# A change to a kernel

A Trainium2 kernel in raw Bass. Each change is traced through the code before it is run; then its result is given, and at the end why.

## The inputs

From the reference program:

~~~python
D_MODEL = 1024
BATCH = 1
SEQ = 256
DEPTH = 1
D_MIX = D_MODEL
MLSTM_WIDTH = D_MIX // 2
MLSTM_HEADS = 4
MLSTM_HEAD_DIM = MLSTM_WIDTH // MLSTM_HEADS
MLSTM_CHUNK = 64
CONV_WIDTH = 4
POOL_WIDTH = D_MIX - MLSTM_WIDTH
POOL_WINDOWS = (2, 4, 8, 16)
POOL_GROUPS = len(POOL_WINDOWS)
POOL_GROUP_DIM = POOL_WIDTH // POOL_GROUPS
N_IN = 4 * MLSTM_WIDTH + 2 * MLSTM_HEADS + POOL_WIDTH
N_EXPERTS = 32
TOP_K = 4
D_FF = D_MODEL
SWIGLU_LIMIT = 7.0
SWIGLU_ALPHA = 1.702
EXPERT_BLOCK = 128
EPS = 1e-5
FOX_HEADS = 8
FOX_HEAD_DIM = 128
FOX_WIDTH = FOX_HEADS * FOX_HEAD_DIM
FOX_BLOCK = 128
GDN_HEADS = 8
GDN_HEAD_K = 128
GDN_HEAD_V = 128
GDN_K_WIDTH = GDN_HEADS * GDN_HEAD_K
GDN_V_WIDTH = GDN_HEADS * GDN_HEAD_V
GDN_CONV = 4
GDN_CONV_CH = 2 * GDN_K_WIDTH + GDN_V_WIDTH
GDN_CHUNK = 64
D_FF_2 = 2816
FFN_CONV = 3
EPS_2 = 1e-6
D_IN = sum(IN_SIZES)
_drawn_inputs = setup_inputs
def setup_inputs(seed=0):
    out = dict(first_inputs(seed))
    for name, value in second_inputs(seed + 1).items():
        if name != "x":
            out[name + "_2"] = value
    return out
def setup_inputs(seed=0):
    import zlib
    import numpy as np
    out = dict(_drawn_inputs(seed))
    spreads = {}
    factors = {'ig_b': 64.0, 'b_gate': 8.0, 'b_up': 8.0, 'b_down': 8.0, 'gdn_norm_2': 3.723}
    for name, (base, spread) in spreads.items():
        noise = np.random.default_rng([zlib.crc32(name.encode()), seed]).standard_normal(out[name].shape)
        drawn = base * np.exp(spread * noise) if base else spread * noise
        out[name] = __import__('jax').numpy.asarray(drawn.astype(out[name].dtype))
    for name, factor in factors.items():
        out[name] = (out[name] * factor).astype(out[name].dtype)
    return out
~~~

## The kernel

This version passes the check below. Parts that the changes do not touch are left out, as marked.

~~~python
from contextlib import ExitStack
import numpy as np
import concourse.bass as bass
from concourse import mybir
F32 = mybir.dt.float32
F32R = mybir.dt.float32r
I32 = mybir.dt.int32
U32 = mybir.dt.uint32
ALU = mybir.AluOpType
ACT = mybir.ActivationFunctionType
AX = mybir.AxisListType
P = 128
D = 1024
S = 256
NT = S // P
KC = D // P
# ... lines 17 to 25 left out
    def __init__(self, sem, tag, buf, first=0, slots=SLOTS):
# ... lines 27 to 39 left out
class Banks:
    def __init__(self, sem, tag, ps):
        self.ps = ps
# ... lines 43 to 53 left out
    def claim(self, pe, key):
        b, n = self.at[key]
        if n > 0:
            pe.wait_ge(self.free[b], n)
        return self.ps[:, b, :]
    def filled(self, last, key):
        last.then_inc(self.full[self.at[key][0]], 1)
    def take(self, eng, key):
        b, n = self.at[key]
        eng.wait_ge(self.full[b], n + 1)
        return self.ps[:, b, :]
    def release(self, last, key):
        last.then_inc(self.free[self.at[key][0]], 1)
    def moved(self, eng, key):
        b, n = self.at[key]
        eng.wait_ge(self.free[b], n + 1)
    def done(self, eng, key):
        self.take(eng, key)
class Units:
    BUFS = 4
    def __init__(self, sem, ring, banks, high, low):
        self.sem, self.ring, self.banks, self.high, self.low = sem, ring, banks, high, low
        self.units = []
# ... lines 77 to 91 left out
        return sum(self.units[w][3] is None for w in range(u + 1))
# ... lines 93 to 104 left out
    def ahead(self, eng, who, n):
        for u in range(self.emitted.get(who, 0), min(n + self.BUFS, len(self.units))):
            self.emitted[who] = u + 1
            g, _, q, _ = self.units[u]
            hi = self.buf(self.high, u).rearrange("p (c n) -> p c n", c=KC)
            lo = self.buf(self.low, u).rearrange("p (c n) -> p c n", c=KC)
            if who == "high":
                if u >= self.BUFS:
                    self.used(eng, u - self.BUFS)
                eng.wait_ge(self.ring.loaded[g % self.ring.slots], landed_c(g))
                eng.copy(hi, self.raw(u)).then_inc(self.sem("high_split"), 1)
            elif who == ("low0", "low1")[u % 2]:
                eng.wait_ge(self.sem("high_split"), u + 1)
                eng.tensor_tensor(lo, self.raw(u), hi.bitcast(F32), ALU.subtract).then_inc(self.sem(who + "_split"), 1)
    def ready(self, pe, u):
        pe.wait_ge(self.sem("low%d_split" % (u % 2)), u // 2 + 1)
    def freed(self, sp, g):
        for who in (0, 1):
            n = sum(w[0] <= g for w in self.units[who::2])
            sp.wait_ge(self.sem("low%d_split" % who), n)
class Chain:
    def __init__(self, eng, sem, n=0):
        self.eng, self.sem, self.n = eng, sem, n
# ... lines 128 to 131 left out
    def mark(self, ins):
        self.n += 1
        ins.then_inc(self.sem, 1)
    def wait(self):
        self.eng.wait_ge(self.sem, self.n)
def bcast(ap, n):
    return ap.unsqueeze(2).to_broadcast([ap.shape[0], ap.shape[1], n])
def build(nc, A, out):
    top = ExitStack()
    sems = {}
    def sem(name):
        if name not in sems:
            sems[name] = top.enter_context(nc.semaphore(name))
        return sems[name]
    def sb(name, shape, dt=F32, stack=None):
        return (stack or top).enter_context(nc.sbuf_tensor(name, shape, dt))
    with top:
        ps = top.enter_context(nc.psum_tensor("ps", [P, 8, 512], F32))
# ... lines 150 to 152 left out
        hT = sb("hT", [P, KC, S])
        ident = sb("ident", [P, P])
        tri = sb("tri", [P, P])
        ustrict = sb("ustrict", [P, P])
        ones = sb("ones", [P, 2 * P])
# ... lines 158 to 161 left out
        prm1 = sb("prm1", [P, P])
        prm2 = sb("prm2", [P, P])
# ... lines 164 to 179 left out
        banks = Banks(sem, "bankA", ps)
        k = Kit(nc, sem, ident, ones, stat, x, xn, hT)
# ... lines 182 to 188 left out
        high = sb("high", [P, Units.BUFS, D], F32R)
        low = sb("low", [P, Units.BUFS, D], F32R)
        hTh = sb("hTh", [P, KC, S], F32R)
        hTl = sb("hTl", [P, KC, S], F32R)
        units = Units(sem, ringC, banksC, high, low)
        plan_units(units)
        with ExitStack() as ce:
            yf = [sb("yf_" + w, [P, KC, S], F32R, ce) for w in ("high", "low")]
# ... lines 197 to 205 left out
class Kit:
    def __init__(self, nc, sem, ident, ones, stat, x, xn, hT):
        self.nc, self.sem, self.ident, self.ones, self.stat = nc, sem, ident, ones, stat
        self.x, self.xn, self.hT = x, xn, hT
# ... lines 210 to 222 left out
    def mean(self, v, chain, tag, c, r, eps):
# ... lines 224 to 226 left out
        v.tensor_scalar(c, c, 1.0 / D, eps, ALU.mult, ALU.add).then_inc(self.sem("norm_mean"), 1)
        v.wait_ge(self.sem("norm_root"), self.nth(tag))
    def squares(self, act, tag, n, junk, before=None):
# ... lines 230 to 238 left out
    def scale(self, v, chain, tag, n, eps, order=None):
# ... lines 240 to 248 left out
    def gained(self, v, chain, tag, n, eps, gain, out=None):
# ... lines 250 to 287 left out
        self.before = [ring.nth(EXPERT + s) for s in range(SLOTS)] + [0, 0]
# ... lines 289 to 301 left out
def load_half(sp, A, ring, m, h, e):
    g = EXPERT + 2 * m + h
# ... lines 304 to 327 stand in the diff
        env[n] for n in "prow1 prow2 prm1 prm2 slot iota_cap passes brow f8 e4 iota_e".split())
    pieces, extra = env["pieces"], env["extra"]
# ... lines 330 to 336 left out
    tok = sb("tok", [P, NT, 8])
# ... lines 338 to 378 left out
    with nc.Block() as block:
# ... lines 380 to 417 left out
        def _(act):
# ... lines 419 to 429 left out
            act.activation(rows[:, L, :], rows[:, E, :], ACT.Ln, bias=1.0).then_inc(sem("ln1p"), 1)
            act.wait_ge(sem("nm"), 1)
            act.activation(rows[:, EM, :], rows[:, NM, :], ACT.Exp).then_inc(sem("em"), 1)
# ... lines 433 to 438 left out
            for t in range(NT):
                act.activation(DT[:, t, :, t * P:], DT[:, t, :, t * P:], ACT.Exp).then_inc(sem("decay"), 1)
# ... lines 441 to 450 left out
            for g in range(4):
                if g % 2 == 0:
                    bank = banks.take(act, ("pool", g // 2))
                last = act.activation(yT[:, 4 + g, :], bank[:, (g % 2) * S:(g % 2 + 1) * S], ACT.Copy,
                                      scale=prm1[:, P1["pool_scale"] + g:P1["pool_scale"] + g + 1])
# ... lines 456 to 468 left out
        def _(g):
# ... lines 470 to 503 left out
            g.tensor_tensor(inv[:, :, :], inv[:, :, :], uT[:, :, :], ALU.subtract).then_inc(sem("pooled"), 1)
        @block.vector
        def _(v):
# ... lines 507 to 515 left out
            v.tensor_scalar(rows[:, FX, :], bank[0:4, S:2 * S], gb[:, 1:2], None, ALU.add).then_inc(sem("fx"), 1)
# ... lines 517 to 529 left out
            v.scalar_tensor_tensor(rows[:, NM, :], rows[:, M, :], -1.0, rows[:, B, :], ALU.mult, ALU.subtract)\
                .then_inc(sem("nm"), 1)
# ... lines 532 to 596 left out
            v.tensor_scalar(rs[:, :].unsqueeze(2), mv[:, :, 1:2], EPS1, None, ALU.add).then_inc(sem("hvar"), 1)
# ... lines 598 to 653 left out
            v.tensor_tensor(e4[:, :, :], e4[:, :, :], bcast(es[:, :], TOPK), ALU.mult).then_inc(sem("top_gates"), 1)
# ... lines 655 to 812 left out
def phase_b(nc, A, sem, sb, ring, banks, env):
    x, xn, ident, prm1, slot, gate, iota_cap, passes, brow, f8, e4, iota_e = (
# ... lines 815 to 830 left out
    banks.turn = T_
# ... lines 832 to 856 left out
    with nc.Block() as block:
# ... lines 858 to 888 left out
        def _(v):
# ... lines 890 to 894 left out
            def weights(q):
# ... lines 896 to 901 left out
                elif q:
                    v.tensor_tensor(gate[:, :, :], gate[:, :, :], tmp[:, :, :], ALU.add).then_inc(sem("gates_done"), 1)
# ... lines 904 to 912 left out
            def picks(e, p):
                for t in range(NT):
                    v.tensor_scalar(pick[:, t, :], iota_cap[:, 0, :], slot[:, t, bass.ds(e, 1)],
                                    pass0[:, bass.ds(p, 1)], ALU.subtract, ALU.is_equal).then_inc(sem("picks"), 1)
# ... lines 917 to 950 left out
            for t in range(NT):
                for h in range(2):
                    v.wait_ge(sem("experts_summed"), 2 * t + h + 1)
                    xs = x[:, t, h * 512:(h + 1) * 512]
                    v.tensor_tensor(xs, xs, total(t, h), ALU.add).then_inc(sem("residual_summed"), 1)
        @block.scalar
        def _(act):
# ... lines 958 to 960 left out
            with act.Fori(0, steps) as i:
                bank_moved(act, GATE, i)
                act.activation(sg[:, :], gt[:, :], ACT.Sigmoid, scale=1.702).then_inc(sem("sig"), 1)
# ... lines 964 to 1055 left out
HG = 4
LEVELS = 7
FQ, FK, FV, FF, GQ, GK, GV, GA, GZ, GATE_F, GATE_G = (
    0, 1024, 2048, 3072, 3080, 4104, 5128, 6152, 6168, 7192, 8216)
PIECES_C = [("w_in_2", c + 512 * hg) for hg in range(2)
# ... lines 1061 to 1065 left out
def load_c(sp, A, ring, g):
    name, c0 = PIECES_C[g]
# ... lines 1068 to 1082 left out
    for hg in range(2):
# ... lines 1084 to 1097 left out
UNITS_GROUP, UNITS_E, UNITS_OUT = 28, 56, 88
def product(pe, units, u, out, xh, xl, c, start, stop):
    wh = units.buf(units.high, u)[:, c * P:(c + 1) * P]
    wl = units.buf(units.low, u)[:, c * P:(c + 1) * P]
    pe.matmul(out, wh, xh, start=start, stop=False)
    pe.matmul(out, wh, xl, start=False, stop=False)
    return pe.matmul(out, wl, xh, start=False, stop=stop)
def columns(pe, units, banks, u, keys, xh, xl, before=None):
# ... lines 1106 to 1115 left out
def rows(pe, units, banks, u, keys, xh, xl, before=None):
    bank = [banks.claim(pe, key) for key in keys]
    for q in range(4):
# ... lines 1119 to 1121 left out
        for t in range(NT):
            for c in range(2):
                wh = units.buf(units.high, u + q)[:, c * 512:(c + 1) * 512]
                wl = units.buf(units.low, u + q)[:, c * 512:(c + 1) * 512]
                a = slice(t * P, (t + 1) * P)
                kc = 2 * q + c
                pe.matmul(bank[t], xh[:, kc, a], wh, start=kc == 0, stop=False)
                pe.matmul(bank[t], xh[:, kc, a], wl, start=False, stop=False)
                last = pe.matmul(bank[t], xl[:, kc, a], wh, start=False, stop=kc == KC - 1)
            if q == 3 and t == 0:
                banks.filled(last, keys[0])
# ... lines 1133 to 1139 left out
    n = min(4, FF_CHUNKS - 4 * j)
    ring.load(sp, DOWN0 + j, ring.slot(DOWN0 + j).rearrange("p (c n) -> p c n", c=4)[:, 0:n, :],
              A["w_down_2"][0][4 * j * P:(4 * j + n) * P, :].rearrange("(c p) n -> p c n", p=P))
# ... lines 1143 to 1151 stand in the diff
    temp = xn[0:8, :, :].rearrange("p t (a s) -> p (t a) s", s=S)
    TA, TB, TC, TD, TE, BEG, KD, TF = range(8)
    cols = sb("cols", [P, 6, 8])
    lm = sb("lm", [P, LEVELS, P])
    gT = sb("gT2", [P, 3, HG, S])
    fqk = hT[:, :, :].rearrange("p (a h) s -> p a h s", a=2)
    fv = sb("fv", [P, NT, 512])
    gz = sb("gz", [P, NT, 512])
    X = sb("X", [P, NT, HG, P])
    XT = sb("XT", [P, NT, HG, P])
    work = sb("work", [P, 2, NT, HG * P])
    ATm, T1 = work[:, 0], work[:, 1]
    AT = xn[:, 0, :].rearrange("p (t h n) -> p t h n", t=NT, h=HG)
    attnT = xn[:, 1, :].rearrange("p (t h n) -> p t h n", t=NT, h=HG)
# ... lines 1166 to 1174 stand in the diff
    o = gT[:, 1].rearrange("p h (t n) -> p t h n", t=NT)
    osum = sb("osum", [P, NT, HG])
    prob = work[:, :, :, :].rearrange("p a t n -> p (a t n)")[:, 0:HG * 384].rearrange("p (h n) -> p h n", h=HG)
    probT = hT[:, :, :].rearrange("p c s -> p (c s)")[:, 0:HG * 384].rearrange("p (h n) -> p h n", h=HG)
# ... lines 1179 to 1181 left out
    banks.plan(*[("nm", j) for j in range(4)], "rt", ("rw", 0), ("rw", 1))
    for hg in range(2):
        banks.plan(("gq", hg, 0), ("gq", hg, 1), *([("oT", 0, 0), ("oT", 0, 1)] if hg else []),
                   ("gk", hg, 0), ("gk", hg, 1), *([] if hg else ["cols"]),
                   ("gv", hg, 0), ("gv", hg, 1),
                   ("fq", hg, 0), ("fq", hg, 1), *[("ss", hg, j) for j in range(4)], *[("rb", hg, h) for h in range(HG)],
# ... lines 1188 to 1195 left out
        banks.plan(*[("lo", hg, h) for h in range(HG)], ("u0", hg), ("wT", hg), ("st", hg), ("o0", hg), ("u1", hg),
                   *[("pt", hg, h) for h in range(HG)], ("o1", hg), ("pv", hg, 0), ("pv", hg, 1))
    banks.plan(("gf", 0, 0), ("gf", 0, 1), ("oT", 1, 0), ("oT", 1, 1))
    def heads(bank):
        return bank.rearrange("p (h n) -> p h n", h=HG)
    flat = hT[:, :, :].rearrange("p (t c) n -> p t (c n)", t=NT)
# ... lines 1202 to 1211 stand in the diff
                for i in range(3):
# ... lines 1213 to 1218 stand in the diff
        @block.scalar
        def _(act):
            chain = Chain(act, sem("actC"))
            def ahead(n):
                units.ahead(act, "high", n)
            k.squares(act, "nf", 2, flat)
            for t in range(NT):
                act.wait_ge(sem("norm_scaled"), NT * (k.nth("nf") - 1) + t + 1)
                act.activation(work[:, t].rearrange("p t n -> p (t n)"), xn[:, t, :], ACT.Square, accum_out=stat[:, 12 + t:13 + t])\
# ... lines 1228 to 1251 stand in the diff
                    act.activation(yg[0][:, HG * hg + 2 * j:HG * hg + 2 * j + 2, :],
                                   bank.rearrange("p (h s) -> p h s", h=2), ACT.Copy, scale=prm2[:, 16:17])\
                        .then_inc(sem("yg_high"), 1)
            for hg in range(2):
                u0 = UNITS_GROUP * hg
                for w in range(3):
# ... lines 1258 to 1274 stand in the diff
                    last = act.activation(fqk[:, 0, 2 * j:2 * j + 2, :], bank.rearrange("p (h s) -> p h s", h=2),
                                          ACT.Copy, scale=float(P) ** -0.5)
                    banks.release(last, ("fq", hg, j))
                act.wait_ge(sem("consts2"), 1)
                for j in range(4):
                    bank = banks.take(act, ("ss", hg, j))
                    banks.release(act.activation(work[:, j // 2, j % 2, :], bank, ACT.Ln, bias=eps2[:, 0:1]),
                                  ("ss", hg, j))
                for j in range(4):
                    banks.moved(act, ("ss", hg, j))
                    act.activation(work[:, j // 2, j % 2, :], work[:, j // 2, j % 2, :], ACT.Exp, scale=-0.5)\
                        .then_inc(sem("ss_root"), 1)
                for h in range(HG):
                    act.wait_ge(sem("dlog"), 4 * hg + h + 1)
                    act.activation(attnT[:, :, h, :], attnT[:, :, h, :], ACT.Exp).then_inc(sem("dexp"), 1)
                    bank = banks.take(act, ("rb", hg, h))
                    act.activation(egb[:, h, :], bank[:, P:S], ACT.Exp).then_inc(sem("egb"), 1)
# ... lines 1292 to 1322 left out
                banks.release(act.activation(wTn[:, :, :], heads(bank), ACT.Copy, scale=-1.0), ("wT", hg))
                bank = banks.take(act, ("st", hg))
                banks.release(act.copy(state[:, :, :], heads(bank)), ("st", hg))
                bank = banks.take(act, ("u1", hg))
                banks.release(act.copy(u[:, 1], heads(bank)), ("u1", hg))
                for h in range(HG):
                    bank = banks.take(act, ("pt", hg, h))
                    banks.release(act.copy(probT[:, h, :], bank[:, 0:384]), ("pt", hg, h))
                for j in range(2):
                    bank = banks.take(act, ("pv", hg, j))
                    act.copy(yf[0][:, HG * hg + 2 * j:HG * hg + 2 * j + 2, :], bank.rearrange("p (h s) -> p h s", h=2))\
# ... lines 1334 to 1337 left out
                if hg:
                    ahead(UNITS_E + 2)
                    delta_high(1)
# ... lines 1341 to 1349 stand in the diff
                chain(g.memset(odd, -1.0))
                chain(g.affine_select(out=odd, in_=odd, compare_op=ALU.is_ge, fill=0.0, base=0,
                                      pattern=[[-2 * b, m], [0, b]], channel_multiplier=1))
                chain(g.affine_select(out=odd, in_=odd, compare_op=ALU.is_ge, fill=0.0, base=b - 1,
                                      pattern=[[2 * b, m], [0, b]], channel_multiplier=-1))
# ... lines 1355 to 1361 stand in the diff
                g.wait_ge(sem("kk"), 4 * hg + 4)
                for l in range(LEVELS):
                    if l == 1:
                        units.ahead(g, "low1", u0 + 24)
                    if l in (4, 5):
                        units.ahead(g, "low1", u0 + 24 + 2 * (l - 3))
# ... lines 1368 to 1381 left out
        def _(v):
# ... lines 1383 to 1389 left out
            v.wait_ge(sem("norm_squares"), k.squares_by("nm"))
            chain(v.tensor_tensor(c2, c2, r1, ALU.mult))
            chain(v.tensor_tensor(c2, c2, r1, ALU.mult))
            k.mean(v, chain, "nm", c2, r2, EPS2)
            chain(v.reciprocal(r2, c2))
# ... lines 1395 to 1425 stand in the diff
                    bank = banks.take(v, (name, hg, j))
                    for i in range(4):
                        for a in range(2):
                            ch = 8 * w + HG * hg + 2 * j + a
                            c = gT[:, w, 2 * j + a, :]
                            tap = prm2[:, 17 + 24 * (3 - i) + ch:18 + 24 * (3 - i) + ch]
                            if i == 0:
                                last = v.tensor_scalar(c, bank[:, a * S:(a + 1) * S], tap, None, ALU.mult)
                            else:
                                last = v.scalar_tensor_tensor(c[:, i:], bank[:, a * S:(a + 1) * S - i], tap, c[:, i:],
                                                              ALU.mult, ALU.add)
                            if i < 3:
                                chain.mark(last)
# ... lines 1439 to 1441 left out
            def delta_low(hg):
                for j in range(2):
                    bank = banks.take(v, ("oT", hg, j))
                    v.wait_ge(sem("yg_high"), 2 * hg + j + 1)
                    c = slice(HG * hg + 2 * j, HG * hg + 2 * j + 2)
                    last = v.scalar_tensor_tensor(yg[1][:, c, :], bank.rearrange("p (h s) -> p h s", h=2), prm2[:, 16:17],
                                                  yg[0][:, c, :].bitcast(F32), ALU.mult, ALU.subtract)
                    banks.release(last, ("oT", hg, j))
            for hg in range(2):
# ... lines 1451 to 1456 stand in the diff
                    last = v.tensor_copy(cols[:, :, :], bank[:, 0:48].rearrange("p (a h) -> p a h", a=6))
                    banks.release(last, "cols")
# ... lines 1459 to 1461 left out
                units.ahead(v, "low0", UNITS_GROUP * hg + 16)
                for h in range(HG):
                    bank = banks.take(v, ("rb", hg, h))
                    hh = HG * hg + h
                    for t in range(NT):
                        last = v.tensor_scalar(attnT[:, t, h, :], bank[:, t * P:(t + 1) * P], cols[:, t, hh:hh + 1], 0.0,
                                               ALU.subtract, ALU.min)
# ... lines 1469 to 1476 left out
                for h in range(HG):
                    v.wait_ge(sem("dexp"), 4 * hg + h + 1)
                    v.wait_ge(sem("egb"), 4 * hg + h + 1)
# ... lines 1480 to 1483 left out
                    v.tensor_tensor(egb[:, h, :], egb[:, h, :], gT[:, 0, h, P:S], ALU.mult).then_inc(sem("qdec"), 1)
# ... lines 1485 to 1502 left out
                for t in range(NT):
                    v.wait_ge(sem("ATm"), 2 * LEVELS * hg + t + 1)
                    v.tensor_tensor(XT[:, t], heads(ATm[:, t, :]), ident[:, :].unsqueeze(1).to_broadcast([P, HG, P]),
                                    ALU.add).then_inc(sem("x1T"), 1)
# ... lines 1507 to 1535 left out
                for t in range(NT):
# ... lines 1537 to 1540 left out
                    chain(v.tensor_reduce(osum[:, t, :], vb[:, t], AX.X, ALU.add))
                v.tensor_scalar(osum[:, :, :], osum[:, :, :], 1.0 / P, EPS2, ALU.mult, ALU.add).then_inc(sem("o_mean"), 1)
                v.wait_ge(sem("o_root"), hg + 1)
                chain(v.reciprocal(osum[:, :, :], osum[:, :, :]))
                for t in range(NT):
                    chain.mark(v.tensor_tensor(o[:, t], o[:, t], bcast(osum[:, t, :], P), ALU.mult))
# ... lines 1547 to 1553 left out
        def _(pe):
            def both_f(u, name, hg, before=None):
                columns(pe, units, banks, u, [(name, hg, j) for j in range(2)], hTh, hTl, before)
# ... lines 1557 to 1578 stand in the diff
                    bank = banks.claim(pe, ("oT", hg, j))
                    for i in range(2):
                        for t in range(NT):
                            last = pe.transpose(bank[:, i * S + t * P:i * S + (t + 1) * P], o[:, t, 2 * j + i, :], ident[:, :])
# ... lines 1583 to 1592 stand in the diff
                    for i, r in enumerate((rowp[:, GC, 0:P], rowp[:, GC, P:S], rowp[:, BETA, 0:P], rowp[:, BETA, P:S],
                                           temp[:, BEG, P:S], temp[:, KD, 0:P])):
                        last = pe.transpose(bank[:, 8 * i:8 * i + 8], r, ident[0:8, 0:8])
                    banks.filled(last, "cols")
                both_f(u0 + 8, "gv", hg)
                both_f(u0 + 12, "fq", hg)
                for j in range(4):
                    pe.wait_ge(sem("g_sq"), 4 * hg + j + 1)
                    bank = banks.claim(pe, ("ss", hg, j))
                    banks.filled(pe.matmul(bank, ones[:, 0:P], sq(j), start=True, stop=True), ("ss", hg, j))
                pe.wait_ge(sem("negc"), 1)
                for h in range(HG):
                    bank = banks.claim(pe, ("rb", hg, h))
                    pe.matmul(bank[:, 0:S], sel[:, HG * hg + h, :], rowp[:, GC, :], start=True, stop=True)
                    last = pe.matmul(bank[:, S:2 * S], sel[:, HG * hg + h, :], rowp[:, BETA, :], start=True, stop=True)
                    banks.filled(last, ("rb", hg, h))
                both_f(u0 + 16, "fk", hg)
# ... lines 1610 to 1715 left out
def phase_e(nc, A, sem, sb, ring, banks, k, env):
    x, hT, ident, prm2, prow1, prow2, units, hTh, hTl, yf, yg = (
# ... lines 1718 to 1730 left out
    with nc.Block() as block:
# ... lines 1732 to 1740 left out
        def _(act):
            for n in range(2):
                for i, (w, buf) in enumerate((("gf", sgf), ("gg", sgg))):
                    for j in range(2):
                        units.ahead(act, "high", UNITS_E + 16 * n + 8 * i + 2 * j + 2)
# ... lines 1746 to 1750 left out
                        banks.release(act.activation(buf[:, j, :], bank, ACT.Sigmoid), (w, n, j))
                    for j in range(2):
                        units.ahead(act, "high", UNITS_E + 16 * n + 8 * i + 4 + 2 * j + 2)
                        if w == "gg":
                            act.wait_ge(sem("mixed"), 2 * n + j + 1)
                            act.copy(flat(mix_high, n, j), part[:, j, :]).then_inc(sem("mix_high"), 1)
            units.ahead(act, "high", UNITS_OUT + 4)
            k.prepare(act)
            for n in range(2):
                for t in range(NT):
                    banks.moved(act, ("out", n, t))
                    k.squares_of(act, t, n, 0, junk)
# ... lines 1763 to 1769 stand in the diff
            units.ahead(g, "low1", 4 * UP0 + 3)
        @block.vector
        def _(v):
            def ahead(n):
                units.ahead(v, "low0", n)
            for n in range(2):
                u0 = UNITS_E + 16 * n
                for j in range(2):
                    ahead(u0 + 4 + 2 * j + 2)
# ... lines 1779 to 1783 left out
                for j in range(2):
                    ahead(u0 + 12 + 2 * j + 2)
# ... lines 1786 to 1790 left out
                    v.tensor_tensor(part[:, j, :], part[:, j, :], sgg[:, j, :], ALU.add).then_inc(sem("mixed"), 1)
                for j in range(2):
                    v.wait_ge(sem("mix_high"), 2 * n + j + 1)
                    v.tensor_tensor(flat(mix_low, n, j), part[:, j, :], flat(mix_high, n, j).bitcast(F32),
                                    ALU.subtract).then_inc(sem("mix_low"), 1)
            for n in range(2):
                for t in range(NT):
                    ahead(UNITS_OUT + 4 * n + 3 + t)
                    bank = banks.take(v, ("out", n, t))
                    xs = x[:, t, n * 512:(n + 1) * 512]
# ... lines 1801 to 1807 stand in the diff
            for n in range(2):
                u0 = UNITS_E + 16 * n
                for i, w in enumerate(("gf", "bf", "gg", "bg")):
                    if n == 0 and i == 0:
                        continue
                    xh, xl = ((hTh, hTl), yf, (hTh, hTl), yg)[i]
                    columns(pe, units, banks, u0 + 4 * i, [(w, n, j) for j in range(2)], xh, xl)
# ... lines 1815 to 1818 left out
            bank = banks.claim(pe, "taps")
            for h in range(2):
                n = 3 * FF_CHUNKS
                last = pe.transpose(bank[:, h * n:(h + 1) * n], (prow1, prow2)[h][0:n, :], ident[0:n, 0:n])
# ... lines 1823 to 1829 stand in the diff
    act_high = sb("act_high", [P, FF_CHUNKS, S], F32R)
    act_low = sb("act_low", [P, FF_CHUNKS, S], F32R)
# ... lines 1832 to 1839 left out
    with nc.Block() as block:
# ... lines 1841 to 1856 left out
        def _(act):
            flat = hT[:, :, :].rearrange("p (t c) n -> p t (c n)", t=NT)
            for j in range(NUP):
# ... lines 1860 to 1862 left out
                if j:
                    act.wait_ge(sem("up_act"), j)
                    act.copy(act_high[:, 2 * j - 2:2 * j, :], cv[:, (j - 1) % 2, 1]).then_inc(sem("act_high"), 1)
                units.ahead(act, "high", U0 + 4 * j + 4)
            act.wait_ge(sem("up_act"), NUP)
            act.copy(act_high[:, 2 * NUP - 2:2 * NUP, :], cv[:, (NUP - 1) % 2, 1]).then_inc(sem("act_high"), 1)
# ... lines 1869 to 1876 left out
        def _(g):
            units.ahead(g, "low1", U0 + 4)
            for j in range(NUP):
                units.ahead(g, "low1", U0 + 4 * j + 4)
                g.wait_ge(sem("act_high"), j + 1)
                g.tensor_tensor(act_low[:, 2 * j:2 * j + 2, :], cv[:, j % 2, 1],
                                act_high[:, 2 * j:2 * j + 2, :].bitcast(F32), ALU.subtract).then_inc(sem("act_low"), 1)
            units.ahead(g, "low1", len(units.units))
        @block.vector
        def _(v):
# ... lines 1887 to 1918 left out
            for t in range(NT):
                for n in range(2):
                    bank = banks.take(v, ("dn", t, n))
                    xs = x[:, t, n * 512:(n + 1) * 512]
                    v.tensor_tensor(xs, xs, bank, ALU.add).then_inc(sem("down_added"), 1)
# ... lines 1924 to 1926 left out
        def _(pe):
# ... lines 1928 to 1930 left out
            for c in range(FF_CHUNKS):
# ... lines 1932 to 1935 left out
                for t in range(NT):
                    a = slice(t * P, (t + 1) * P)
                    for n in range(2):
                        wh = units.buf(units.high, u)[:, n * 512:(n + 1) * 512]
                        wl = units.buf(units.low, u)[:, n * 512:(n + 1) * 512]
# ... lines 1941 to 1954 left out
    arrays, A = {}, {}
# ... lines 1956 to 1958 left out
        A[name] = nc.dram_tensor(f"in_{name}", a.shape, mybir.dt.from_np(a.dtype), kind="ExternalInput").ap()
# ... lines 1960 to 1963 left out
~~~

## The check

Each version is built for the chip and then run in the instruction-level simulator with its race detector on. The run must end, and the outputs must be finite and agree with the reference within bounds. A version can fail by a data race, a semaphore race, a deadlock, NaN or inf, wrong values, a read of memory that it has not written, or a refusal by the build. The simulator fills memory that was never written with NaN and refuses most reads of bytes that still belong to an earlier tile.

## Change 1, to the kernel above

~~~diff
--- before.py
+++ after.py
@@ -304,24 +304,26 @@
     w = A[("w_gate", "w_up", "w_down")[m]][0]
     ring.load(sp, g, ring.slot(g).rearrange("p (c n) -> p c n", c=4),
               w[bass.ds(e, 1), h * 512:(h + 1) * 512, :].rearrange("a (c p) n -> p (a c) n", p=P))
-def evacuate_split(k, v, banks, tag, g, high, low):
-    def low_part(j):
-        v.wait_ge(k.sem(tag + "_high"), j + 1)
-        c = slice(2 * j, 2 * j + 2)
-        v.tensor_tensor(low[:, c, :], k.hT[:, c, :], high[:, c, :].bitcast(F32), ALU.subtract)\
-            .then_inc(k.sem(tag + "_low"), 1)
-    for j in range(KC // 2):
-        bank = banks.take(v, (tag, j))
-        last = v.tensor_tensor(k.hT[:, 2 * j:2 * j + 2, :], bank.rearrange("p (c t) -> p c t", c=2),
-                               bcast(g[:, 2 * j:2 * j + 2], S), ALU.mult)
-        banks.release(last, (tag, j))
-        if j:
-            low_part(j - 1)
-    low_part(KC // 2 - 1)
-def high_parts(k, act, banks, tag, high):
-    for j in range(KC // 2):
-        banks.moved(act, (tag, j))
-        act.copy(high[:, 2 * j:2 * j + 2, :], k.hT[:, 2 * j:2 * j + 2, :]).then_inc(k.sem(tag + "_high"), 1)
+def low_parts(k, v, banks, tag, g, high, low):
+    for c in range(KC):
+        bank = banks.take(v, (tag, c // 2))
+        v.wait_ge(k.sem(tag + "_high"), c + 1)
+        last = v.scalar_tensor_tensor(low[:, c, :], bank[:, c % 2 * S:(c % 2 + 1) * S], g[:, c:c + 1],
+                                      high[:, c, :].bitcast(F32), ALU.mult, ALU.subtract)
+        if c % 2:
+            banks.release(last, (tag, c // 2))
+        else:
+            last.then_inc(k.sem(tag + "_even_low"), 1)
+def high_parts(k, act, banks, tag, g, high):
+    for c in range(KC):
+        bank = banks.take(act, (tag, c // 2))
+        act.activation(high[:, c, :], bank[:, c % 2 * S:(c % 2 + 1) * S], ACT.Copy, scale=g[:, c:c + 1])\
+            .then_inc(k.sem(tag + "_high"), 1)
+def split_ready(k, pe, banks, tag, c):
+    if c % 2:
+        banks.moved(pe, (tag, c // 2))
+    else:
+        pe.wait_ge(k.sem(tag + "_even_low"), c // 2 + 1)
 def phase_a(nc, A, sem, sb, ring, banks, k, env):
     x, xn, hT, ident, tri, ustrict, ones, sel = (env[n] for n in "x xn hT ident tri ustrict ones sel".split())
     prow1, prow2, prm1, prm2, slot, iota_cap, passes, brow, f8, e4, iota_e = (
@@ -1143,9 +1145,7 @@
 def phase_c(nc, A, sem, sb, ring, banks, k, env):
     x, xn, hT, ident, tri, ustrict, ones, sel, prm2, gain, units, hTh, hTl, yf, yg, prm1, prow1, prow2, stat = (
         env[n] for n in "x xn hT ident tri ustrict ones sel prm2 gain units hTh hTl yf yg prm1 prow1 prow2 stat".split())
-    tok = prm1[:, 0:NT * 24].rearrange("p (t n) -> p t n", t=NT)
     eps2 = sb("eps2", [P, 1])
-    wg2 = sb("wg2", [P, KC, 24])
     rb = sb("rb", [8, 3])
     rowp = sb("rowp", [8, 3, S])
     NEGC, GC, BETA = range(3)
@@ -1166,9 +1166,12 @@
     def sq(j):
         return (X, XT)[j // 2][:, j % 2].rearrange("p h n -> p (h n)")
     vb = sb("vb", [P, NT, HG, P])
+    wg2 = X.rearrange("p t h n -> p (t h) n")
+    wg2_high, wg2_low = (yf[0][:, 4 * i:4 * i + 4, :].rearrange("p c (a n) -> p (c a) n", a=2) for i in range(2))
     kbg = sb("kbg", [P, HG, P])
     kdec = sb("kdec", [P, HG, P])
     egb = sb("egb", [P, HG, P])
+    tok = egb[:, 0:2, :].rearrange("p a n -> p (a n)")
     u = gT[:, 2].rearrange("p h (t n) -> p t h n", t=NT)
     wTn = sb("wTn", [P, HG, P])
     state = sb("state", [P, HG, P])
@@ -1202,10 +1205,6 @@
     with nc.Block() as block:
         @block.sync
         def _(sp):
-            sp.dma_start(wg2[:, :, 0:8], A["w_in_2"][0][:, FF:FF + 8].rearrange("(c p) n -> p c n", p=P))\
-                .then_inc(sem("wg2_in"), 16)
-            sp.dma_start(wg2[:, :, 8:24], A["w_in_2"][0][:, GA:GA + 16].rearrange("(c p) n -> p c n", p=P))\
-                .then_inc(sem("wg2_in"), 16)
             for i, name in enumerate(("fox_f_bias_2", "gdn_a_log_2", "gdn_dt_bias_2")):
                 sp.dma_start(rb[:, i:i + 1], A[name].rearrange("a h -> h a")).then_inc(sem("rb_in"), 16)
             for h, prow in enumerate((prow1, prow2)):
@@ -1213,6 +1212,10 @@
                     sp.dma_start(prow[FF_CHUNKS * i:FF_CHUNKS * (i + 1), :],
                                  A["ffn_conv_w_2"][0, i, h * FF_CHUNKS * P:(h + 1) * FF_CHUNKS * P]
                                  .rearrange("(c p) -> c p", p=P)).then_inc(sem("taps_in"), 16)
+            sp.wait_ge(sem("wg2_zeroed"), 1)
+            for i, c0 in enumerate((FF, GA, GA + 8)):
+                sp.dma_start(wg2[:, :, 32 * i:32 * i + 8], A["w_in_2"][0][:, c0:c0 + 8].rearrange("(c p) n -> p c n", p=P))\
+                    .then_inc(sem("wg2_in"), 16)
             for g in range(2, 14 + 2):
                 units.freed(sp, g - 2)
                 load_c(sp, A, ring, g)
@@ -1228,24 +1231,30 @@
                     .then_inc(sem("norm_squares"), 1)
                 if t == 0:
                     k.root(act, "nf", 2)
+            ahead(-3)
             k.root(act, "nm", 3)
+            ahead(-1)
+            high_parts(k, act, banks, "nm", prm2[:, 0:8], hTh)
             ahead(0)
-            high_parts(k, act, banks, "nm", hTh)
-            bank = banks.take(act, "rt")
-            banks.release(act.copy(tok[:, :, :], bank[:, 0:NT * 24].rearrange("p (t n) -> p t n", t=NT)), "rt")
-            act.wait_ge(sem("rb_in"), 48)
-            chain(act.activation(rb[:, 1:2], rb[:, 1:2], ACT.Exp))
-            banks.moved(act, ("rw", 0))
-            for a, b in ((TA, TC), (TB, TD)):
-                chain(act.activation(temp[:, b, :], temp[:, a, :], ACT.Abs))
-                chain(act.activation(temp[:, b, :], temp[:, b, :], ACT.Exp, scale=-1.0))
-            for b in (TC, TD):
-                act.activation(temp[:, b, :], temp[:, b, :], ACT.Ln, bias=1.0).then_inc(sem("rows_ln"), 1)
-            bank = banks.take(act, ("rw", 1))
-            banks.release(act.activation(rowp[:, BETA, :], bank[0:8, 0:S], ACT.Sigmoid), ("rw", 1))
-            act.wait_ge(sem("gc_rows"), 2)
-            act.activation(temp[:, BEG, P:S], rowp[:, GC, P:S], ACT.Exp).then_inc(sem("eg_rows"), 1)
-            act.activation(temp[:, KD, 0:P], temp[:, KD, 0:P], ACT.Exp).then_inc(sem("eg_rows"), 1)
+            act.wait_ge(sem("wg2_in"), 48)
+            act.copy(wg2_high, wg2).then_inc(sem("wg2_high"), 1)
+            def gate_columns():
+                bank = banks.take(act, "rt")
+                banks.release(act.copy(tok[:, :], bank[:, 0:S]), "rt")
+            def gate_rows():
+                act.wait_ge(sem("rb_in"), 48)
+                chain(act.activation(rb[:, 1:2], rb[:, 1:2], ACT.Exp))
+                banks.moved(act, ("rw", 0))
+                for a, b in ((TA, TC), (TB, TD)):
+                    chain(act.activation(temp[:, b, :], temp[:, a, :], ACT.Abs))
+                    chain(act.activation(temp[:, b, :], temp[:, b, :], ACT.Exp, scale=-1.0))
+                for b in (TC, TD):
+                    act.activation(temp[:, b, :], temp[:, b, :], ACT.Ln, bias=1.0).then_inc(sem("rows_ln"), 1)
+                bank = banks.take(act, ("rw", 1))
+                banks.release(act.activation(rowp[:, BETA, :], bank[0:8, 0:S], ACT.Sigmoid), ("rw", 1))
+                act.wait_ge(sem("gc_rows"), 2)
+                act.activation(temp[:, BEG, P:S], rowp[:, GC, P:S], ACT.Exp).then_inc(sem("eg_rows"), 1)
+                act.activation(temp[:, KD, 0:P], temp[:, KD, 0:P], ACT.Exp).then_inc(sem("eg_rows"), 1)
             def delta_high(hg):
                 for j in range(2):
                     bank = banks.take(act, ("oT", hg, j))
@@ -1258,17 +1267,23 @@
                     if hg and w == 1:
                         delta_high(0)
                     for j in range(2):
-                        ahead(u0 + 4 * w + 2 * j + 3)
+                        if hg == w == 0 and j == 1:
+                            ahead(4)
+                            gate_columns()
+                        else:
+                            ahead(u0 + 4 * w + 2 * j + 3)
                         banks.moved(act, (("gq", "gk", "gv")[w], hg, j))
                         part = gT[:, w, 2 * j:2 * j + 2, :]
                         act.activation(part, part, ACT.Silu).then_inc(sem("g_silu"), 1)
+                    if hg == w == 0:
+                        gate_rows()
                 ahead(u0 + 12)
                 act.wait_ge(sem("g_silu"), 6 * hg + 4)
                 for j in range(4):
                     act.activation(sq(j), gT[:, j // 2, 2 * (j % 2):2 * (j % 2) + 2, :].rearrange("p h s -> p (h s)"),
                                    ACT.Square).then_inc(sem("g_sq"), 1)
                 if hg == 0:
-                    act.wait_ge(sem("nm_low"), 4)
+                    banks.moved(act, ("nm", KC // 2 - 1))
                 for j in range(2):
                     ahead(u0 + 12 + 2 * j + 2)
                     bank = banks.take(act, ("fq", hg, j))
@@ -1341,9 +1356,12 @@
         @block.gpsimd
         def _(g):
             chain = Chain(g, sem("poolC"))
+            g.memset(X[:, :, :, :], 0.0).then_inc(sem("wg2_zeroed"), 1)
             chain(g.memset(eps2[:, :], EPS2))
             chain(g.memset(lm[:, :, :], 0.0))
             for l in range(LEVELS):
+                if l == 3:
+                    units.ahead(g, "low1", 0)
                 b = 1 << l
                 odd = lm[:, l, :].rearrange("p (m o r) -> p m o r", o=2, r=b)[:, :, 1, :]
                 m = P // (2 * b)
@@ -1355,7 +1373,6 @@
             chain(g.memset(negmask[:, :], 0.0))
             g.affine_select(out=negmask[:, :], in_=negmask[:, :], compare_op=ALU.is_ge, fill=-1e30, base=0,
                             pattern=[[-1, P]], channel_multiplier=1).then_inc(sem("consts2"), 1)
-            units.ahead(g, "low1", 0)
             for hg in range(2):
                 u0 = UNITS_GROUP * hg
                 units.ahead(g, "low1", u0 + 20)
@@ -1395,31 +1412,36 @@
             chain(v.tensor_tensor(r2, r2, r1, ALU.mult))
             for t in range(NT):
                 v.tensor_scalar(xn[:, t, :], xn[:, t, :], r2[:, t:t + 1], None, ALU.mult).then_inc(sem("norm_scaled"), 1)
+            units.ahead(v, "low0", -3)
+            low_parts(k, v, banks, "nm", prm2[:, 0:8], hTh, hTl)
             units.ahead(v, "low0", 0)
-            evacuate_split(k, v, banks, "nm", prm2[:, 0:8], hTh, hTl)
+            v.wait_ge(sem("wg2_high"), 1)
+            v.tensor_tensor(wg2_low, wg2, wg2_high.bitcast(F32), ALU.subtract).then_inc(sem("wg2_low"), 1)
             for t in range(NT):
                 v.scalar_tensor_tensor(x[:, t, :], x[:, t, :], r1[:, t:t + 1], gain[:, :], ALU.mult, ALU.mult)\
                     .then_inc(sem("residual"), 1)
-            v.wait_ge(sem("rb_in"), 48)
-            bank = banks.take(v, ("rw", 0))
-            v.tensor_scalar(temp[:, TA, :], bank[0:8, 0:S], rb[:, 0:1], None, ALU.add)
-            last = v.tensor_scalar(temp[:, TB, :], bank[0:8, S:2 * S], rb[:, 2:3], None, ALU.add)
-            banks.release(last, ("rw", 0))
-            v.wait_ge(sem("rows_ln"), 2)
-            chain.mark(v.scalar_tensor_tensor(temp[:, TE, :], temp[:, TA, :], 0.0, temp[:, TC, :], ALU.min, ALU.subtract))
-            chain(v.scalar_tensor_tensor(temp[:, TF, :], temp[:, TB, :], 0.0, temp[:, TD, :], ALU.max, ALU.add))
-            chain(v.tensor_scalar(temp[:, TF, :], temp[:, TF, :], rb[:, 1:2], -1.0, ALU.mult, ALU.mult))
-            chain(v.tensor_tensor_scan(temp[:, TA, :], ones[0:8, :], temp[:, TE, :], 0.0, ALU.mult, ALU.add))
-            v.tensor_scalar(rowp[:, NEGC, :], temp[:, TA, :], -1.0, None, ALU.mult).then_inc(sem("negc"), 1)
-            for t in range(NT):
-                chain(v.tensor_tensor_scan(rowp[:, GC, t * P:(t + 1) * P], ones[0:8, 0:P],
-                                           temp[:, TF, t * P:(t + 1) * P], 0.0, ALU.mult, ALU.add))
-            v.tensor_scalar(temp[:, KD, 0:P], rowp[:, GC, 0:P], -1.0, rowp[:, GC, P - 1:P], ALU.mult, ALU.add)\
-                .then_inc(sem("gc_rows"), 1)
-            v.tensor_copy(temp[:, TC, 0:P], rowp[:, GC, 0:P]).then_inc(sem("gc_rows"), 1)
-            v.wait_ge(sem("eg_rows"), 2)
-            banks.moved(v, ("rw", 1))
-            v.tensor_tensor(temp[:, BEG, P:S], temp[:, BEG, P:S], rowp[:, BETA, P:S], ALU.mult).then_inc(sem("beg"), 1)
+            def gate_rows():
+                v.wait_ge(sem("rb_in"), 48)
+                bank = banks.take(v, ("rw", 0))
+                v.tensor_scalar(temp[:, TA, :], bank[0:8, 0:S], rb[:, 0:1], None, ALU.add)
+                last = v.tensor_scalar(temp[:, TB, :], bank[0:8, S:2 * S], rb[:, 2:3], None, ALU.add)
+                banks.release(last, ("rw", 0))
+                units.ahead(v, "low0", 5)
+                v.wait_ge(sem("rows_ln"), 2)
+                chain.mark(v.scalar_tensor_tensor(temp[:, TE, :], temp[:, TA, :], 0.0, temp[:, TC, :], ALU.min, ALU.subtract))
+                chain(v.scalar_tensor_tensor(temp[:, TF, :], temp[:, TB, :], 0.0, temp[:, TD, :], ALU.max, ALU.add))
+                chain(v.tensor_scalar(temp[:, TF, :], temp[:, TF, :], rb[:, 1:2], -1.0, ALU.mult, ALU.mult))
+                chain(v.tensor_tensor_scan(temp[:, TA, :], ones[0:8, :], temp[:, TE, :], 0.0, ALU.mult, ALU.add))
+                v.tensor_scalar(rowp[:, NEGC, :], temp[:, TA, :], -1.0, None, ALU.mult).then_inc(sem("negc"), 1)
+                for t in range(NT):
+                    chain(v.tensor_tensor_scan(rowp[:, GC, t * P:(t + 1) * P], ones[0:8, 0:P],
+                                               temp[:, TF, t * P:(t + 1) * P], 0.0, ALU.mult, ALU.add))
+                v.tensor_scalar(temp[:, KD, 0:P], rowp[:, GC, 0:P], -1.0, rowp[:, GC, P - 1:P], ALU.mult, ALU.add)\
+                    .then_inc(sem("gc_rows"), 1)
+                v.tensor_copy(temp[:, TC, 0:P], rowp[:, GC, 0:P]).then_inc(sem("gc_rows"), 1)
+                v.wait_ge(sem("eg_rows"), 2)
+                banks.moved(v, ("rw", 1))
+                v.tensor_tensor(temp[:, BEG, P:S], temp[:, BEG, P:S], rowp[:, BETA, P:S], ALU.mult).then_inc(sem("beg"), 1)
             def conv(w, name, hg):
                 for j in range(2):
                     units.ahead(v, "low0", UNITS_GROUP * hg + 4 * w + 2 * j + 2)
@@ -1451,6 +1473,8 @@
                 conv(0, "gq", hg)
                 if hg:
                     delta_low(0)
+                else:
+                    gate_rows()
                 conv(1, "gk", hg)
                 if hg == 0:
                     bank = banks.take(v, "cols")
@@ -1557,22 +1581,25 @@
             def both_t(u, name, hg):
                 rows(pe, units, banks, u, [(name, hg, t) for t in range(NT)], hTh, hTl)
             k.transposes(pe, banks, "nm")
-            pe.wait_ge(sem("wg2_in"), 32)
-            for j in range(4):
-                banks.moved(pe, ("nm", j))
-            bank = banks.claim(pe, "rt")
-            for t in range(NT):
+            def gate_columns():
+                pe.wait_ge(sem("wg2_low"), 1)
+                bank = banks.claim(pe, "rt")
                 for c in range(KC):
-                    last = pe.matmul(bank[:, 24 * t:24 * t + 24], hT[:, c, t * P:(t + 1) * P], wg2[:, c, :],
-                                     start=c == 0, stop=c == KC - 1)
-            banks.filled(last, "rt")
-            banks.moved(pe, "rt")
-            for b, parts in ((0, (0, 8)), (1, (16,))):
-                bank = banks.claim(pe, ("rw", b))
-                for i, w0 in enumerate(parts):
-                    for t in range(NT):
-                        last = pe.transpose(bank[0:8, i * S + t * P:i * S + (t + 1) * P], tok[:, t, w0:w0 + 8], ident[:, :])
-                banks.filled(last, ("rw", b))
+                    wh, wl = wg2_high[:, c, :], wg2_low[:, c, :]
+                    pe.matmul(bank[:, 0:S], wh, hTh[:, c, :], start=c == 0, stop=False)
+                    pe.matmul(bank[:, 0:S], wh, hTl[:, c, :], start=False, stop=False)
+                    last = pe.matmul(bank[:, 0:S], wl, hTh[:, c, :], start=False, stop=c == KC - 1)
+                banks.filled(last, "rt")
+            def gate_rows(c):
+                if c != KC // 2:
+                    return
+                banks.moved(pe, "rt")
+                for b, parts in ((0, (0, 1)), (1, (2,))):
+                    bank = banks.claim(pe, ("rw", b))
+                    for i, q in enumerate(parts):
+                        last = pe.matmul(bank[0:8, i * S:(i + 1) * S], ident[:, 32 * q:32 * q + 8], tok[:, :],
+                                         start=True, stop=True)
+                    banks.filled(last, ("rw", b))
             def outputs_transposed(hg):
                 pe.wait_ge(sem("o_done"), NT * hg + NT)
                 for j in range(2):
@@ -1583,10 +1610,12 @@
                     banks.filled(last, ("oT", hg, j))
             for hg in range(2):
                 u0 = UNITS_GROUP * hg
-                both_f(u0 + 0, "gq", hg, None if hg else lambda c: pe.wait_ge(sem("nm_low"), c // 2 + 1))
+                both_f(u0 + 0, "gq", hg, None if hg else lambda c: split_ready(k, pe, banks, "nm", c))
                 if hg:
                     outputs_transposed(0)
-                both_f(u0 + 4, "gk", hg)
+                else:
+                    gate_columns()
+                both_f(u0 + 4, "gk", hg, None if hg else gate_rows)
                 if hg == 0:
                     pe.wait_ge(sem("beg"), 1)
                     bank = banks.claim(pe, "cols")
@@ -1763,7 +1792,7 @@
                 if n == 0:
                     units.ahead(act, "high", UNITS_OUT + 8)
             k.root(act, "nn", 0)
-            high_parts(k, act, banks, "nn", hTh)
+            high_parts(k, act, banks, "nn", prm2[:, 8:16], hTh)
             units.ahead(act, "high", 4 * UP0 + 3)
         @block.gpsimd
         def _(g):
@@ -1801,7 +1830,7 @@
                     banks.release(v.tensor_tensor(xs, xs, bank, ALU.add), ("out", n, t))
             chain = Chain(v, sem("dveE"))
             k.scale(v, chain, "nn", 0, EPS2)
-            evacuate_split(k, v, banks, "nn", prm2[:, 8:16], hTh, hTl)
+            low_parts(k, v, banks, "nn", prm2[:, 8:16], hTh, hTl)
             units.ahead(v, "low0", 4 * UP0 + 3)
         @block.tensor
         def _(pe):
@@ -1823,7 +1852,7 @@
             banks.filled(last, "taps")
             k.transposes(pe, banks, "nn")
             columns(pe, units, banks, 4 * UP0, [("up", 0, h) for h in range(2)], hTh, hTl,
-                    lambda c: pe.wait_ge(sem("nn_low"), c // 2 + 1))
+                    lambda c: split_ready(k, pe, banks, "nn", c))
 def phase_d(nc, A, out, sem, sb, ring, banks, k, env):
     x, xn, hT, ident, prm2, gain, prow1, prow2, units, hTh, hTl = (
         env[n] for n in "x xn hT ident prm2 gain prow1 prow2 units hTh hTl".split())
~~~

### Trace

1. Hunks in the diff's order.
- `low_parts`, `high_parts` and `split_ready` replace `evacuate_split`. They touch the `nm`/`nn` banks, `hTh`, `hTl`, and the semaphores `_high` and `_even_low`.
- The tensor `wg2` goes, and so does `tok`, which was a view of `prm1`. `wg2` becomes a view of `X`, its parts views of `yf[0]`, and `tok` a view of `egb`.
- Sync: three gate-weight DMAs, now behind `wg2_zeroed`, with `wg2_in` reaching 48.
- Scalar: `ahead(-3)`, `ahead(-1)` and `ahead(0)`, a `wg2_high` copy, and `gate_columns`/`gate_rows` moved into the `w == 0` trip.
- GpSimd: memset of `X`; `low1` ahead moved to `l == 3`.
- Vector: `ahead(-3)`, `low_parts`, `wg2_low`, and `gate_rows` after `conv(0)` with a new `ahead(5)`.
- Tensor: split matmuls into `rt`, selection matmuls into `rw`, `gate_rows` as the `before` of `gk`.
- Phase E: the same split helpers for `nn`.

2. `low_parts` and `high_parts`. Does Scalar read a bank while Vector reads it? Scalar reads half c, then increments `_high`; Vector waits `c + 1` before reading half c. For c=0 Scalar may go on to the c=1 half of the same bank while Vector reads the c=0 half. The PSUM page of the Trainium skill says two engines reading one bank and quadrant at once collide, reads included. Both engines take bank 0 once full. After Scalar's c=0, `_high` is 1 and Vector may start on `bank[:, 0:S]` while Scalar starts on `bank[:, S:2S]`. No printed line orders those two accesses. Whether the checker flags a read against a read is not shown, so this stays a possible fault.

3. `split_ready`. Even c waits `_even_low` at `c // 2 + 1`: c=0 gives 1, c=4 gives 3, c=6 gives 4. Odd c waits the bank's release, which rides on Vector's odd write. Each column of `hTl` is covered, and `hTh` through the `_high` wait. Closed.

4. `wg2` in `X`. GpSimd memsets all of `X` and increments `wg2_zeroed`; sync waits 1, then writes columns 0:8, 32:40 and 64:72 of each of 8 rows of 128. Scalar waits 48, the full sum of three DMAs, before `act.copy(wg2_high, wg2)`. Vector follows `wg2_high` 1. Nothing unwritten is read. `sq(j)` overwrites `X` later on Scalar, after a `gk` release from Vector that follows the `wg2_low` instruction. Closed.

5. `wg2_high` and `wg2_low` in `yf[0]`. The views are chunks 0..3 and 4..7, each [128, 8, 128]. The next writer is Scalar at `("pv", hg, j)`, whose bank is filled by Tensor after these matmuls, and matmuls complete in program order. Closed.

6. `rt` values. The output is [128, 256], with gate rows at 0..7, 32..39 and 64..71. `ident[:, 32 * q:32 * q + 8]` picks those rows. Bank `rw` 0 gets q=0 (FF) and q=1 (GA), and `rw` 1 gets q=2 (GA+8), which matches the former columns 0, 8 and 16. `egb` is next written after `rb` banks, filled later on Tensor. Closed. Whether `before` runs only once per c lies in left-out lines of `columns`.

7. Unit splitting at the start. `ahead` emits u up to `min(n + 4, ...)`. Scalar: `ahead(-3)` gives u=0, `ahead(-1)` u=1,2 and `ahead(0)` u=3. Vector's `ahead(-3)` waits `high_split` 1 and `ahead(0)` (u=2) waits 3. GpSimd waits 2 and 4. What Scalar needs from Vector before it issues them stands ahead of Vector's `ahead(-3)`, and `wg2_in` depends only on GpSimd's memset, which precedes GpSimd's own splits. Closed.

8. Scalar in the hg=0, w=0 trip.
- j=0: `ahead(u0 + 4 * w + 2 * j + 3)` is `ahead(3)`, so u=4,5,6. These wait for Tensor's use of units 0, 1 and 2.
- j=1: `ahead(4)`, so u=7. The total on `high_split` is now 8.
- Then `gate_columns()`, the wait for `gq` 1, the Silu, and `gate_rows()`.

Does `ahead(4)` block? It needs unit 3 used by `gq`, and Tensor reaches that without `rt`. It passes.

9. Vector in the same stretch. `conv(0, "gq", 0)` calls `ahead(2)` (u=4, waits 5) and `ahead(4)` (u=6, waits 7), and both are met. Next comes `gate_rows()`: it takes `("rw", 0)`, which Tensor fills at c=4 of `gk` once Scalar has released `rt`. It writes TA and TB and releases. Then it runs `units.ahead(v, "low0", 5)`. `emitted["low0"]` is 8, and `min(5 + 4, ...)` is 9, so u=8 is emitted. As 8 is even, `eng.wait_ge(self.sem("high_split"), u + 1)` waits for 9.

10. Who makes the ninth `high_split`? Only the `who == "high"` branch increments it, and Scalar has emitted u=0..7. Its next call is `ahead(7)` at w=1, j=0, after `gate_rows()`. Inside `gate_rows` Scalar runs the Abs, Exp and Ln steps, increments `rows_ln`, takes `("rw", 1)`, then stops at `act.wait_ge(sem("gc_rows"), 2)`. Vector's two `gc_rows` increments are issued after its wait for `high_split` 9. So Vector waits for Scalar's ninth split, and Scalar waits for Vector's `gc_rows`.

11. Can unit 8 be split earlier elsewhere? Its high copy needs `used(eng, 4)`, the use of unit 4 by `gk`, so no earlier phase can have emitted it. The printed Scalar `gate_rows` body holds no `ahead`. The cycle therefore closes on every schedule.

12. Remaining places. In bank order, `rt`, `rw` and `gq` keep their plan, and only the issue order across different banks changes. The `gk` selection matmuls need `rt` released, which step 8 gives. In phase E the helper arguments agree with their definitions, `prm2[:, 8:16]` giving eight columns.

13. Weighing. The two-reader overlap in step 2 is possible only if the check treats it as a conflict, and the passing structure of the helper suggests no certain failure. The wait for 9 against a `high_split` that can only reach 8 holds on every schedule. The forecast is a deadlock between Vector and Scalar in the first head group of phase C.

Verdict before the run: it deadlocks (chance of passing: 4 in 100).

### Result

The version failed with a data race.

~~~text
PsumBankConflict: PSUM bank conflict (core 0): DVE READ(ps) and the earlier Activation READ(ps) both use PSUM bank 0, partitions 0-31, and nothing orders them: the earlier instruction is Activation instruction #139 and engine DVE is only synchronized with Activation instructions through #138.
Prior Instruction I-1957 : ACT Activation wait:S[bankC_full0]>=1 out=[dt.float32r@hTh_set+256:[[2048, 128], [1, 256]]] in=[dt.float32@ps_set+256:[[4096, 128], [1, 256]], 0, dt.float32@prm2_set+1:[[128, 128], [1, 1]], 0] func=ActivationFunctionType.Copy  update:S[nm_high]++1
Current Instruction I-2656 : DVE TensorScalarPtr wait:S[nm_high]>=1 out=[dt.float32r@hTl_set:[[2048, 128], [1, 256]]] in=[dt.float32@ps_set:[[4096, 128], [1, 256]], dt.float32@prm2_set:[[128, 128], [1, 1]], dt.float32@hTh_set:[[2048, 128], [1, 256]]] op0=AluOpType.mult reverse0=False op1=AluOpType.subtract reverse1=False apply_transpose=False is_tensor_scalar_addr=False is_scalar_tensor_tensor=True is_tensor_tensor_scan=False negate_second_output=False  update:S[nm_even_low]++1
~~~

## Trying a fix

Step 2 names this fault. In PSUM bank 0, Vector's first `low_parts` read, admitted by `nm_high` 1 from Activation #138, meets Activation #139 reading `ps_set+256`. Vector must wait for both halves. The `ahead` of steps 9 to 11 deadlocks afterwards, so it goes too.

~~~diff
--- before.py
+++ after.py
@@ -308,5 +308,5 @@
     for c in range(KC):
         bank = banks.take(v, (tag, c // 2))
-        v.wait_ge(k.sem(tag + "_high"), c + 1)
+        v.wait_ge(k.sem(tag + "_high"), c // 2 * 2 + 2)
         last = v.scalar_tensor_tensor(low[:, c, :], bank[:, c % 2 * S:(c % 2 + 1) * S], g[:, c:c + 1],
                                       high[:, c, :].bitcast(F32), ALU.mult, ALU.subtract)
@@ -1427,5 +1427,4 @@
                 last = v.tensor_scalar(temp[:, TB, :], bank[0:8, S:2 * S], rb[:, 2:3], None, ALU.add)
                 banks.release(last, ("rw", 0))
-                units.ahead(v, "low0", 5)
                 v.wait_ge(sem("rows_ln"), 2)
                 chain.mark(v.scalar_tensor_tensor(temp[:, TE, :], temp[:, TA, :], 0.0, temp[:, TC, :], ALU.min, ALU.subtract))
~~~

Vector now waits for 2, 4, 6 or 8, so Scalar has left each bank before Vector reads it; this cures `nn` as well. Scalar needs nothing that Vector issues in or after that `low_parts` for those counts. Unit 8's low part moves to `conv(1, "gk", 0)`, after `gate_rows`, and no `gk` product needs it. The remaining risk is a race or wrong value that the early stop hid, or a surprise in the left-out lines of `columns`. Chance of passing: 80 in 100.

The patched version passed the check.

The run confirms that the two edits together pass, though not on a chip. The changed wait cures the collision, and the shared helper mends `nn` too. It gives up the overlap of Vector's even-half read with Scalar's odd-half read of one bank. The deleted `ahead` only moves unit 8's low part later. That hunk had no run of its own, so the deadlock rests on the recount.

## Why change 1 failed

The rule that decides the case stands in the Trainium skill's PSUM page: two engines in one bank and quadrant at once raise `PSUM_COLLISION`, reads against reads included, and the readers mostly get wrong data. Different columns do not separate them. A chip would be harmed whenever the reads overlap.

The replaced `evacuate_split` was safe because Vector alone read the bank, while Scalar waited `banks.moved` and copied from `k.hT`.

The trace in hindsight. Step 2 found the exact pair, then set it aside with "Whether the checker flags a read against a read is not shown, so this stays a possible fault". The PSUM page it cited counts reads against reads, and the check runs with its race detector on. The printed waits left the pair unordered on every schedule, so it was certain for a race detector.

Step 13 leaned on "the passing structure of the helper", but that helper is new and the passing one had a single reader of the bank. It also ranked by certainty without asking which comes first. The first `low_parts` trip precedes `gate_rows` on Vector.

The deadlock of steps 9 to 11 recounts correctly, but no run showed it, since the race stopped the check first.

To carry over. When two engines access one PSUM bank in the same 32-partition quadrant, check that each pair of their accesses is ordered, one way or the other, reads against reads and different columns included. A wait for the producer of the half being consumed does not order the other engine's later access to the other half. Where two faults of the run lie on one engine, rank first the one whose instructions are reached first.
